# A change to a kernel

A Trainium2 kernel in raw Bass. Each change is traced through the code before it is run; then its result is given, and at the end why.

## The inputs

From the reference program:

~~~python
D_MODEL = 1024
BATCH = 1
SEQ = 256
DEPTH = 1
CHUNK = 64
ATTN_HEADS = 8
ATTN_KV_HEADS = 2
HEAD_DIM = 64
ATTN_WIDTH = ATTN_HEADS * HEAD_DIM
KV_WIDTH = ATTN_KV_HEADS * HEAD_DIM
ATTN_SCALE = HEAD_DIM ** -0.5
IDX_HEADS = 4
IDX_DIM = 64
IDX_ROPE_DIM = 32
IDX_SCALE = (IDX_HEADS ** -0.5) * (IDX_DIM ** -0.5)
IDX_TOPK_MAX = 256
QUERY_BLOCK = 128
POOL_GROUPS = 4
POOL_WINDOWS = (2, 4, 8, 16)
POOL_WIDTH = 512
POOL_GROUP_DIM = POOL_WIDTH // POOL_GROUPS
N_EXPERTS = 32
TOP_K = 4
EXPERT_DIM = D_MODEL
SWIGLU_ALPHA = 1.702
SWIGLU_LIMIT = 7.0
EXPERT_BLOCK = 256
ROPE_THETA = 10000.0
NORM_EPS = 1e-6
IN_SPLITS = (ATTN_WIDTH, KV_WIDTH, KV_WIDTH, IDX_HEADS * IDX_DIM, IDX_DIM, IDX_HEADS, POOL_WIDTH, D_MODEL, D_MODEL)
IN_WIDTH = ATTN_WIDTH + 2 * KV_WIDTH + IDX_HEADS * IDX_DIM + IDX_DIM + IDX_HEADS + POOL_WIDTH + 2 * D_MODEL
kernel_name = "hybrid_dsa_pool_moe_block"
_drawn_inputs = setup_inputs
def setup_inputs(seed: int = 0) -> dict:
    key = jax.random.key(seed)
    ks = jax.random.split(key, 24)
    L = DEPTH
    def normal(k, shape, scale):
        return jax.random.normal(k, shape, jnp.float32) * scale
    x = normal(ks[0], (BATCH, SEQ, D_MODEL), 1.0)
    offsets = jax.random.randint(ks[1], (BATCH, 1), 0, 16, dtype=jnp.int32) * CHUNK
    positions = jnp.arange(SEQ, dtype=jnp.int32)[None, :] + offsets
    return {
        "x": x,
        "positions": positions,
        "norm1_g": 1.0 + normal(ks[2], (L, D_MODEL), 0.05),
        "w_in": normal(ks[3], (L, D_MODEL, IN_WIDTH), D_MODEL ** -0.5),
        "q_norm_g": 1.0 + normal(ks[4], (L, HEAD_DIM), 0.05),
        "k_norm_g": 1.0 + normal(ks[5], (L, HEAD_DIM), 0.05),
        "idx_k_norm_g": 1.0 + normal(ks[6], (L, IDX_DIM), 0.05),
        "idx_k_norm_b": normal(ks[7], (L, IDX_DIM), 0.05),
        "w_branch_attn": normal(ks[8], (L, ATTN_WIDTH, D_MODEL), ATTN_WIDTH ** -0.5),
        "pool_mix_w": normal(ks[9], (L, POOL_GROUPS, POOL_GROUP_DIM, POOL_GROUP_DIM), POOL_GROUP_DIM ** -0.5),
        "pool_scale": 1.0 + normal(ks[10], (L, POOL_WIDTH), 0.05),
        "w_branch_pool": normal(ks[11], (L, POOL_WIDTH, D_MODEL), POOL_WIDTH ** -0.5),
        "w_out": normal(ks[12], (L, D_MODEL, D_MODEL), D_MODEL ** -0.5),
        "norm2_g": 1.0 + normal(ks[13], (L, D_MODEL), 0.05),
        "router_w": normal(ks[14], (L, D_MODEL, N_EXPERTS), D_MODEL ** -0.5),
        "router_b": normal(ks[15], (L, N_EXPERTS), 0.01),
        "w_gate_up": normal(ks[16], (L, N_EXPERTS, D_MODEL, 2 * EXPERT_DIM), D_MODEL ** -0.5),
        "b_gate_up": normal(ks[17], (L, N_EXPERTS, 2 * EXPERT_DIM), 0.02),
        "w_down": normal(ks[18], (L, N_EXPERTS, EXPERT_DIM, D_MODEL), EXPERT_DIM ** -0.5),
        "b_down": normal(ks[19], (L, N_EXPERTS, D_MODEL), 0.02),
    }
def setup_inputs(seed=0):
    import zlib
    import numpy as np
    out = dict(_drawn_inputs(seed))
    spreads = {}
    factors = {'q_norm_g': 2.762, 'b_gate_up': 5.549, 'b_down': 6.459}
    for name, (base, spread) in spreads.items():
        noise = np.random.default_rng([zlib.crc32(name.encode()), seed]).standard_normal(out[name].shape)
        drawn = base * np.exp(spread * noise) if base else spread * noise
        out[name] = __import__('jax').numpy.asarray(drawn.astype(out[name].dtype))
    for name, factor in factors.items():
        out[name] = (out[name] * factor).astype(out[name].dtype)
    return out
~~~

## The kernel

This version passes the check below. Parts that the changes do not touch are left out, as marked.

~~~python
import concourse.bass as bass
from concourse import mybir
from contextlib import ExitStack
P = 128
SEQ = 256
D = 1024
NB = SEQ // P
KC = D // P
HEADS, KV, HD = 8, 2, 64
IH, ID, IROPE = 4, 64, 32
CHUNK = 64
N_SEL = 64
GROUPS, PW = 4, 512
WINDOWS = (2, 4, 8, 16)
E, TOPK = 32, 4
T = 64
PAIRS = E // 2
# ... lines 18 to 24 left out
K_IDENT, K_TRI, K_ONES, K_IOTA, K_INVF = 0, 128, 256, 384, 448
K_W = 480
R_QG, R_KG, R_IG, R_IB, R_RB = 0, 64, 128, 192, 256
R_W = 288
P_G1, P_PS, P_G2 = 0, 8, 12
P_W = 20
GU_SLOTS, DN_SLOTS = 8, 2
# ... lines 32 to 34 left out
EARLY = 5
UW = 4096
HW = 2048
# ... lines 38 to 49 left out
def block_kernel(nc, x_d, pos_d, w_in, w_a, w_b, w_out, mix_d, router_d, w_gu, w_dn, b_dn,
# ... lines 51 to 56 left out
    with ctx:
        def sb(name, width, dt=f32, parts=P):
            return ctx.enter_context(nc.sbuf_tensor(name, [parts, width], dt))
        def sem(name):
            return ctx.enter_context(nc.semaphore(name))
# ... lines 62 to 66 left out
        gu_slot = [slot[s] for s in (0, 1, 6, 7, 3, 9, 4, 8)]
# ... lines 68 to 79 left out
        hT_t, siga_t, sigp_t = (scr[:, HW * j:HW * j + HW] for j in range(3))
        gu_sb, gu1_t = scr[:, 0:1024], scr[:, 1024:2048]
        actT_t, dsb = scr[:, 2048:3072], scr[:, 3072:4096]
# ... lines 83 to 89 left out
        consts = sb("consts", K_W)
        rows = sb("rows", R_W)
        cols = sb("cols", P_W)
        bgu_t = sb("bgu", E * KC * 2)
# ... lines 94 to 98 left out
        rank_t = sb("rank", NB * E)
        g2_t = sb("g2", KC)
        gat_t = sb("gates", NB * E)
        ident = consts[:, K_IDENT:K_IDENT + P]
        tri = consts[:, K_TRI:K_TRI + P]
        ones = consts[:, K_ONES:K_ONES + P]
        iota = consts[:, K_IOTA:K_IOTA + T]
        invf = consts[:, K_INVF:K_INVF + 32]
# ... lines 107 to 121 left out
        gate_t = [[xn_t[:, :], ptb[:, 0:HW]], [half[4], half[5]]]
        wo = [v3(slot[5][:, :], 4), v3(slot[2][:, :], 4)]
        out_w = [wo[0][:, :, 0:512], wo[0][:, :, 512:1024], wo[1][:, :, 0:512], wo[1][:, :, 512:1024]]
        out_t1, out_s1, out_u = v3(xn_t[:, :], 4), v3(sigp_t[:, 0:512], 4), sigp_t[:, 512:1024]
# ... lines 126 to 137 left out
        gu1 = gu1_t.rearrange("p (c g s) -> p c g s", c=KC, g=2)
        actT = [v3(actT_t[:, 512 * e:512 * e + 512], KC) for e in range(2)]
        sg, up1 = v3(gu_sb[:, 0:512], KC), v3(gu_sb[:, 512:1024], KC)
        sel = selb.rearrange("p (b e s) -> p b e s", b=NB, e=2)
# ... lines 142 to 148 stand in the diff
        GATE_BANKS = [[bank[j] for j in (2, 3, 4, 5)], [bank[j] for j in (0, 1, 2, 3)]]
        TB = [bank[6], bank[7]]
        SUM = [[bank[4], bank[0]], [bank[5], bank[1]]]
        GB, DB, TU, XY, SB = bank[0:2], bank[2], [bank[3], bank[6]], bank[4:6], bank[7]
# ... lines 153 to 158 left out
        gu_in = [sem(f"gu_in{s}") for s in range(GU_SLOTS)]
        gu_used = [sem(f"gu_used{s}") for s in range(GU_SLOTS)]
        dn_in = [sem(f"dn_in{j}") for j in range(DN_SLOTS)]
        dn_used = [sem(f"dn_used{j}") for j in range(DN_SLOTS)]
        bgu_in, g2_in, turned_ready, turned_read = sem("bgu_in"), sem("g2_in"), sem("turned_ready"), sem("turned_read")
# ... lines 164 to 166 left out
        rw_in, bd_in = sem("rw_in"), sem("bd_in")
# ... lines 168 to 174 left out
        roped = sem("roped")
        relu_ready, relu_used = sem("relu_ready"), sem("relu_used")
        mixedT_ready = sem("mixedT_ready")
        att_masked, att_exp, prob_ready = sem("att_masked"), sem("att_exp"), sem("prob_ready")
        merged_ready, x2_ready = sem("merged_ready"), sem("x2_ready")
        lg_ready, ex_ready, gates_ready = sem("lg_ready"), sem("ex_ready"), sem("gates_ready")
        n_ready = sem("n_ready")
        chosen_ready = sem("chosen_ready")
        gatesT_ready, gatesT_read = sem("gatesT_ready"), sem("gatesT_read")
        out_done = sem("out_done")
        count_ready, count_read = sem("count_ready"), sem("count_read")
        sel_ready, selg_ready, rank_down = sem("sel_ready"), sem("selg_ready"), sem("rank_down")
        gu_done = [gu_used[3], gu_used[7]]
# ... lines 188 to 195 stand in the diff
        d_done, d_copied = dn_used[1], sem("d_copied")
        JOBS = ["T0", "T1", "S", "X0", "X1", "Y0", "Y1", "Y2", "Y3"]
        done = {j: sem(f"{j}_done") for j in JOBS}
        read = {j: sem(f"{j}_read") for j in JOBS}
        groups = [(C_K, 290), (C_K + 290, 290), (C_Q, 512), (C_POOL, 512),
                  (C_GA, 512), (C_GA + 512, 512), (C_GP, 512), (C_GP + 512, 512)]
        def pre_unit_src(u):
            if u < 16:
                c0, n = groups[u // 2]
                k0 = 4 * (u % 2)
                return w_in[k0 * P:(k0 + 4) * P, c0:c0 + n].rearrange("(k p) n -> p k n", p=P), n * 4
# ... lines 207 to 209 left out
        def gu_src(e, i):
            return w_gu[bass.ds(e * D + i * 2 * P, 2 * P), :].rearrange("(p k) n -> p (k n)", k=2)
# ... lines 212 to 227 left out
        def _(sp):
            def unit_free(u):
                if u < 8 and u % 2 == 1:
                    sp.wait_ge(job_ready, u + 1)
                elif u < 8:
                    sp.wait_ge(unit_used[u], 1)
                elif u < 16:
                    sp.wait_ge(prod_done, N_PROD * (u // 4 - 1))
                elif u in LAST_OF_BRANCH:
# ... lines 237 to 239 left out
            def pre_unit(u):
# ... lines 241 to 245 left out
                elif u >= HALVES:
# ... lines 247 to 250 left out
            def load_gu(i, e):
                sp.dma_start(gu_slot[i][:, :], gu_src(e, i % 4)).then_inc(gu_in[i], 16)
# ... lines 253 to 258 left out
            first = v3(half[0][:, 0:w], 4)
            for h in range(2):
                sp.dma_start(x[:, 0, 512 * h:512 * h + 512], x_d[0:P, 512 * h:512 * h + 512]).then_inc((x_in[0], x_rest)[h], 16)
                sp.dma_start(first[:, 2 * h:2 * h + 2, :], src[:, 2 * h:2 * h + 2, :]).then_inc((weights_begun, unit_in[0])[h], 16)
# ... lines 263 to 267 left out
            sp.sem_inc(gu_in[3], 16)
# ... lines 269 to 283 left out
            sp.dma_start(early[0], gu_src(0, 3)[:, 0:HW]).then_inc(early_in[0], 16)
# ... lines 285 to 287 left out
            def gates_a(expert, used, first=0, end=4):
                for i in range(first, end):
                    sp.wait_ge(gu_used[i], used)
                    load_gu(i, expert)
            def gates_b(expert, used, first=0, end=4):
                for i in range(first, end):
                    sp.wait_ge(gu_used[4 + i], used)
                    load_gu(4 + i, expert + 1)
# ... lines 296 to 299 left out
            def downs_b(expert, used):
                for j in range(DN_SLOTS):
                    sp.wait_ge(dn_used[j], used)
# ... lines 303 to 314 stand in the diff
                gates_a(2 * p, p, 0, ahead)
                downs_a(2 * p - 2, 2 * p - 1)
                gates_a(2 * p, p, ahead, 4)
                gates_b(2 * p, p, 0, ahead)
                downs_b(2 * p - 2, 2 * p)
                gates_b(2 * p, p, ahead, 4)
            sp.wait_ge(n_ready, 1)
            n = sp.value_load(n_t[0:1, 0:1], min_val=PAIRS, max_val=4 * PAIRS)
            downs_a(2 * EARLY - 2, 2 * EARLY - 1)
            with sp.Fori(EARLY - 1, n - 1) as it:
                here, q, q2, q3 = sp.snap(2 * ((it + 1) % PAIRS)), sp.snap(it + 1), sp.snap(2 * it + 2), sp.snap(2 * it + 3)
                gates_a(here, q)
                downs_b(sp.snap(2 * (it % PAIRS)), q2)
                gates_b(here, q)
                downs_a(here, q3)
            last = sp.snap(n + 0)
            sp.wait_ge(gu_used[0], last)
            sp.dma_start(gu_slot[0][:, :], dn_src(E - 1, 0)).then_inc(last_in[0], 16)
            sp.wait_ge(gu_used[1], last)
            for r in range(2):
                sp.dma_start(gu_slot[1][:, HW * r:HW * r + HW], dn_src(E - 1, 1)[:, HW * r:HW * r + HW]).then_inc(last_in[1 + r], 16)
# ... lines 336 to 341 left out
        def _(pool_e):
            pool_e.wait_ge(unit_in[0], 16)
            pool_e.dma_start(consts[:, P:K_W], consts_d[:, P:K_W]).then_inc(small_in, 16)
            pool_e.dma_start(rows[:, :], rows_d.to_broadcast([P, R_W])).then_inc(small_in, 16)
            pool_e.dma_start(posi[:, :], pos_d).then_inc(small_in, 16)
            pool_e.wait_ge(unit_in[2], 16)
            pool_e.dma_start(bands_t, bands_d).then_inc(late_in, 16)
            pool_e.dma_start(mixw, mix_d.rearrange("g c d -> c g d")).then_inc(late_in, 16)
            pool_e.dma_start(bgu_t[:, :], bgu_d).then_inc(bgu_in, 16)
            for k in range(2):
# ... lines 352 to 362 stand in the diff
                act.wait_ge(ms_ready, which)
                nc.scalar.activation(small[:, col:col + n], small[:, col:col + n], ACT.Sqrt).then_inc(root_ready, 1)
            act.dma_start(ident, consts_d[:, 0:P]).then_inc(ident_in, 16)
            act.dma_start(cols[:, :], cols_d).then_inc(cols_in, 16)
            for s in (*gu_copied, act_ready, d_copied, d_copied, read["T0"], read["T1"], read["S"]):
# ... lines 368 to 378 left out
            def job(j, dst):
                for b in range(NB):
# ... lines 381 to 383 left out
                    nc.scalar.activation(dst[:, b, :], src, ACT.Copy, scale=small[:, 128 + b:129 + b]).then_inc(job_read, 1)
            def copy_p1(g, gate):
                act.wait_ge(prod_done, N_PROD * g + 1)
                nc.scalar.activation(gate[:, 0, 0:512], GATE_BANKS[g][0][:, :], ACT.Copy).then_inc(p1_copied, 1)
            def gate_rest(g, gate, b, half, count):
                act.wait_ge(prod_read, N_SUM * g + count)
                t = gate[:, b, 512 * half:512 * half + 512]
                nc.scalar.activation(t, t, ACT.Sigmoid, scale=small[:, 128 + b:129 + b]).then_inc(gate_done, 1)
            def tcopy(j, dst, n=BANK, func=ACT.Copy):
# ... lines 393 to 408 left out
            tcopy(TJ_KI, kiT_t[:, :], SEQ)
# ... lines 410 to 441 left out
            nc.scalar.activation(out_u, bank[0][:, :], ACT.Copy).then_inc(p1_copied, 1)
            tcopy(TJ_M + 2, hT[:, 0:4, P:2 * P])
            for b in range(NB):
# ... lines 445 to 448 left out
                act.wait_ge(xn_ready, NB + 2 * b + 1)
                nc.scalar.activation(xn[:, b, :], x[:, b, :], ACT.Copy, scale=small[:, 128 + b:129 + b]).then_inc(xn_ready, 1)
            for b in range(NB):
# ... lines 452 to 459 stand in the diff
                nc.scalar.activation(gu_sb[:, 0:512], GB[0][:, :], ACT.Copy).then_inc(gu_copied[0], 1)
            def sigmoid(count):
                act.wait_ge(clipped, count)
                nc.scalar.activation(sg, gu1[:, :, 0, :], ACT.Sigmoid, scale=ALPHA).then_inc(sig_ready, 1)
            def copy_d(e, count):
                act.wait_ge(d_done, count)
                nc.scalar.activation(dsb[:, 512 * e:512 * e + 512], DB[:, :], ACT.Copy).then_inc(d_copied, 1)
            def pair(q, q1, q2, q3, last):
                act.wait_ge(done["S"], q)
                nc.scalar.activation(selgT, SB[:, :], ACT.Copy).then_inc(read["S"], 1)
                copy_gu(1, q, q2)
                sigmoid(q2)
                copy_d(0, q2)
                if not last:
                    copy_gu(0, q1, q3)
                    sigmoid(q3)
                    copy_d(1, q3)
            copy_gu(0, 1, 1)
            sigmoid(1)
# ... lines 479 to 485 stand in the diff
            nc.scalar.activation(dsb[:, 512:1024], DB[:, :], ACT.Copy).then_inc(last_copied, 1)
            for b in range(NB):
                act.wait_ge(sum_done, 2 * b + 1)
                nc.scalar.activation(x[:, b, 0:512], SUM[b][0][:, :], ACT.Copy).then_inc(out_ready[0], 1)
        @block.vector
        def _(dve):
# ... lines 492 to 502 left out
            def gained(j, c0, b, gain):
                dve.wait_ge(t_ready, j + 1)
                g = cols[:, gain + c0:gain + c0 + 4].unsqueeze(2).to_broadcast([P, 4, P])
                V.tensor_tensor(hT[:, c0:c0 + 4, b * P:b * P + P], v3(TB[j % 2][:, :], 4), g, ALU.mult).then_inc(t_read[j % 2], 1)
            for j in range(4):
                dve.sem_inc(read[f"Y{j}"], 3)
# ... lines 509 to 553 left out
            q4 = qq.rearrange("p b (h n) -> p b h n", h=HEADS)
# ... lines 555 to 592 left out
            rope(k4, [kdup[:, :, :, 0:64], kdup[:, :, :, 64:128]], KV, 32, 1).then_inc(roped, 1)
            dve.wait_ge(roped, 1)
# ... lines 595 to 600 left out
            V.tensor_copy(kd4[:, :, 1, IROPE:], ki3[:, :, IROPE:]).then_inc(roped, 1)
            dve.wait_ge(roped, 2)
            rope(qi4, [qi4], IH, 16, 2).then_inc(roped, 1)
            dve.wait_ge(roped, 3)
# ... lines 605 to 611 left out
            rope(q4, [q4], HEADS, 32, 1).then_inc(roped, 1)
            dve.wait_ge(roped, 4)
# ... lines 614 to 654 left out
            for b in range(NB):
                nk = P * (b + 1)
                per = BANK // nk
                first = TJ_S0 if b == 0 else TJ_S1
                if b == 1:
                    dve.wait_ge(t_ready, TJ_X + 4)
                for j in range(HEADS // per):
                    dve.wait_ge(t_ready, first + j + 1)
                    h0 = 4 * (j // 2) + j % 2 if b == 1 else j
                    V.scalar_tensor_tensor(out=att[b][:, h0:h0 + 2 * per - 1:2, :], in0=v3(TB[(first + j) % 2][:, :], per),
                                           scalar=SCALE, in1=pen[:, b, 0:nk].unsqueeze(1).to_broadcast([P, per, nk]),
                                           op0=ALU.mult, op1=ALU.add).then_inc(t_read[(first + j) % 2], 1)
# ... lines 667 to 674 left out
            def take_pooled(j):
                dve.wait_ge(t_ready, TJ_POOL + j + 1)
                V.tensor_tensor(pooledT[:, 2 * j:2 * j + 2, :], v3(TB[(TJ_POOL + j) % 2][:, :], 2),
                                cols[:, P_PS + 2 * j:P_PS + 2 * j + 2].unsqueeze(2).to_broadcast([P, 2, SEQ]),
# ... lines 679 to 705 left out
            def out_part(i):
# ... lines 707 to 717 left out
                elif i >= 2:
# ... lines 719 to 742 left out
                V.tensor_tensor(out, a, b, op).then_inc(out_sums_ready, 1)
            def out_add(*which):
                x11, x12, x21, x22 = x[:, 0, 0:512], x[:, 0, 512:1024], x[:, 1, 0:512], x[:, 1, 512:1024]
                u4 = sigp_t[:, 0:512]
# ... lines 747 to 761 stand in the diff
                dve.wait_ge(xn_ready, NB + 2 * b + 1)
                root_and_reciprocal(128 + b, 1, 1.0 / D, 4 + b)
                j = TJ_R[b]
                dve.wait_ge(t_ready, j + 1)
                V.scalar_tensor_tensor(out=lgp[:, b, 0:E], in0=TB[j % 2][:, 0:E], scalar=small[:, 128 + b:129 + b],
                                       in1=rows[:, R_RB:R_RB + E], op0=ALU.mult, op1=ALU.add).then_inc(t_read[j % 2], 1)
                dve.wait_ge(t_read[j % 2], j // 2 + 1)
                step(V.max(out=tops[:, 8 * b:8 * b + 8], in_=lgp[:, b, 0:E]))
                step(V.memset(tops[:, 8 * b + TOPK:8 * b + 8], PAD))
                step(V.match_replace(out=rwork[:, b, :], in_to_replace=tops[:, 8 * b:8 * b + 8], in_values=lgp[:, b, :], imm_value=REPL))
                V.tensor_scalar(msk[:, b, :], rwork[:, b, 0:E], -3.395e38, None, ALU.is_lt).then_inc(chosen_ready, 1)
                V.tensor_scalar(small[:, 190 + b:191 + b], tops[:, 8 * b:8 * b + 1], -1.0, None, ALU.mult).then_inc(lg_ready, 1)
                dve.wait_ge(chosen_ready, b + 1)
            for i in range(3):
                out_sum(i)
# ... lines 777 to 792 stand in the diff
            V.tensor_copy(first_cnt, TB[j % 2][:, P:P + E])
            V.tensor_scalar(first_off, TB[j % 2][:, P:P + E], BIG_RANK, None, ALU.add).then_inc(t_read[j % 2], 1)
            dve.wait_ge(t_read[j % 2], j // 2 + 1)
# ... lines 796 to 799 left out
            out_add(10)
# ... lines 801 to 805 left out
            V.tensor_tensor(rank[:, 1, :], TB[j % 2][:, 0:E], notm[:, 1, :], ALU.add).then_inc(t_read[j % 2], 1)
# ... lines 807 to 812 left out
            V.tensor_tensor(first_cnt, TU[0][:, 0:E], first_cnt, ALU.add).then_inc(count_read, 1)
# ... lines 814 to 821 left out
            def make_gates():
# ... lines 823 to 826 left out
                V.tensor_tensor(gat, gex, small[:, 220:222].unsqueeze(2).to_broadcast([P, NB, E]), ALU.mult).then_inc(gates_ready, 1)
                dve.wait_ge(gates_ready, 1)
            def take_xgT(count):
                for h in range(2):
                    dve.wait_ge(done[f"X{h}"], count)
                    g = g2_t[:, 4 * h:4 * h + 4].unsqueeze(2).to_broadcast([P, 4, P])
                    V.tensor_tensor(xgT[:, 4 * h:4 * h + 4, :], v3(XY[h][:, :], 4), g, ALU.mult).then_inc(read[f"X{h}"], 1)
            def scale_gates(p, sels, made, made2, turned):
                dve.wait_ge(sel_ready, sels)
                if turned is not None:
                    dve.wait_ge(done["S"], turned)
                for b in range(NB):
                    g = gat[:, b, bass.ds(2 * p, 2)].unsqueeze(2).unsqueeze(2).to_broadcast([P, 2, 2, T])
# ... lines 840 to 845 left out
                dve.wait_ge(done["X1"], made)
# ... lines 847 to 849 left out
            def swiglu(e, expert, cnt, cnt1):
                for h in range(2):
                    dve.wait_ge(done[f"T{h}"], cnt)
                    bias = bgu[:, bass.ds(expert, 1), 4 * h:4 * h + 4, :].rearrange("p e c g -> p (e c) g")
                    V.tensor_tensor(gu1[:, 4 * h:4 * h + 4, :, :], v4(TU[h][:, :], 4, 2),
                                    bias.unsqueeze(3).to_broadcast([P, 4, 2, T]), ALU.add).then_inc(read[f"T{h}"], 1)
                for h in range(2):
                    dve.wait_ge(read[f"T{h}"], cnt1)
# ... lines 858 to 867 left out
            def add_to_x(count):
                for j in range(4):
                    b, h = j // 2, j % 2
                    dve.wait_ge(done[f"Y{j}"], count)
                    V.tensor_tensor(x[:, b, 512 * h:512 * h + 512], XY[h][:, :], x[:, b, 512 * h:512 * h + 512],
                                    ALU.add).then_inc(read[f"Y{j}"], 1)
            def pair(here, after, after2, sels, q, q1, q2, q3, q4, first, last):
                if not first:
                    add_to_x(q2)
                copy_gu(1, q)
                if not last:
                    take_xgT(q1)
                swiglu(1, 2 * here + 1, q2, q3)
                if not last:
                    add_to_x(q3)
                    copy_gu(0, q1)
                    swiglu(0, 2 * after, q3, q4)
                    scale_gates(after, sels, q1, q4, q)
                    make_sel(after2)
# ... lines 887 to 892 left out
            dve.wait_ge(turned_ready, 1)
            V.tensor_copy(bgu_t[:, :].rearrange("p (e j k g) -> p e j k g", e=E, j=2, k=4),
                          DB[:, :].rearrange("p (k e j g) -> p e j k g", k=4, e=E, j=2)).then_inc(turned_read, 1)
            dve.wait_ge(turned_read, 1)
# ... lines 897 to 907 left out
        def _(pe):
            MM = nc.tensor.matmul
            for j in range(DN_SLOTS):
                pe.sem_inc(dn_used[j], 1)
            for j in range(4):
                pe.sem_inc(done[f"Y{j}"], 2)
# ... lines 914 to 920 left out
            def transposes(j, srcs):
                dst = t_job(j)
                for k, s in enumerate(srcs):
                    ins = nc.tensor.transpose(dst[:, k * P:k * P + P], s, ident)
# ... lines 925 to 933 left out
            def free_banks(j):
                if j == BJ_WB:
                    pe.wait_ge(prod_read, N_SUM)
                elif j == BJ_WB + 1:
                    pe.wait_ge(prod_read, N_SUM + 5)
                elif j == BJ_WA:
                    pe.wait_ge(prod_read, 2 * N_SUM)
                elif j >= 3:
                    pe.wait_ge(job_read, 2 * (j - 2))
            def projection(j, between=None, under={}):
                free_banks(j)
                n = groups[j][1]
                for half in range(2):
# ... lines 947 to 952 left out
                    for b in range(NB):
                        for k in range(4):
# ... lines 955 to 959 left out
                            ins = MM(bank[PAIR[j][b]][:, 0:n], hT[:, kc, b * P:b * P + P], w[:, k, :],
                                     start=kc == 0, stop=kc == KC - 1)
                            if between is not None and (half, b, k) == (0, 0, 2):
                                between()
                        if between is not None and (half, b) == (0, 0):
                            short_read(pe, TJ_X + 3)
                        elif between is not None and (half, b) == (0, 1):
# ... lines 967 to 971 left out
            def branch(b, j0, u0, nk, lhs, between=()):
                j = j0 + b
                free_banks(j)
                for k in range(nk):
                    for at, call in between:
# ... lines 977 to 980 left out
                    for h in range(2):
                        ins = MM(bank[PAIR[j][h]][:, :], lhs[:, k, b * P:b * P + P], w[:, k % 2, 512 * h:512 * h + 512],
# ... lines 983 to 988 left out
            for _ in range(4):
                MM(bank[5][:, 0:256], zeros[:, 0:P], zeros, start=True, stop=True)
            pe.wait_ge(ident_in, 16)
            def turn_x(b):
# ... lines 993 to 1006 stand in the diff
            for j in range(1, 4):
                projection(j)
            def turn_k():
                pe.wait_ge(roped, 1)
                transposes(TJ_K, [kdup[:, b, kv, :] for b in range(NB) for kv in range(KV)])
            def turn_qi():
                pe.wait_ge(roped, 3)
# ... lines 1014 to 1016 left out
            def index_scores(b):
# ... lines 1018 to 1021 left out
                for i in range(2):
                    for par in range(2):
                        r = 64 * par
                        ins = MM(dst[par][:, i * nk:i * nk + nk], qiT[r:r + 64, i, b * P:b * P + P], kiT_t[r:r + 64, 0:nk],
# ... lines 1026 to 1028 left out
            def turn_q(b):
                pe.wait_ge(roped, 4)
                transposes(TJ_Q + b, [qq[:, b, P * g:P * g + P] for g in range(4)])
            def scores(b, pair):
# ... lines 1033 to 1035 left out
                j = (TJ_S0, TJ_S1)[b] + 2 * pair
                dst = [t_job(j + par) for par in range(2)]
                for i in range(per):
                    for par in range(2):
                        h = 4 * pair + par + 2 * i
                        r = 64 * par
                        ins = MM(dst[par][:, i * nk:i * nk + nk], qT[r:r + 64, h // 2, b * P:b * P + P], kT[r:r + 64, h // 4, 0:nk],
# ... lines 1043 to 1049 left out
            def mix(j):
# ... lines 1051 to 1053 left out
                for i in range(2):
                    g = 2 * j + i
                    MM(dst[:, i * SEQ:i * SEQ + P], pool[:, 0, g * P:g * P + P], bands[:, g, 0, :], start=True, stop=True)
                    MM(dst[:, i * SEQ + P:(i + 1) * SEQ], pool[:, 0, g * P:g * P + P], bands[:, g, 1, :], start=True, stop=False)
                    ins = MM(dst[:, i * SEQ + P:(i + 1) * SEQ], pool[:, 1, g * P:g * P + P], bands[:, g, 2, :], start=False, stop=True)
                ins.then_inc(t_ready, 1)
            def pooled(j):
                short_read(pe, TJ_MIX + 2)
                dst = t_job(TJ_POOL + j)
                for i in range(2):
                    g = 2 * j + i
                    ins = MM(dst[:, i * SEQ:(i + 1) * SEQ], mixw[:, g, :], mixedT[:, g, :], start=True, stop=True)
                ins.then_inc(t_ready, 1)
            def attended(b):
                short_read(pe, TJ_P1 + 4)
                dst = t_job(TJ_O + b)
                for kv in range(KV):
                    for par in range(2):
                        for kb in range(b + 1):
                            h0 = 4 * kv + par
                            ins = MM(dst[64 * par:64 * par + 64, kv * 2 * P:(kv + 1) * 2 * P],
# ... lines 1075 to 1135 left out
            def router(b, g, last):
# ... lines 1137 to 1143 left out
                for k in range(4):
                    ins = MM(TB[j % 2][:, 0:E], hT[:, 4 * g + k, 0:P], rw[:, 4 * g + k, :],
                             start=not last and k == 0, stop=last and k == 3)
                if last:
                    ins.then_inc(t_ready, 1)
            def ranks(b):
                pe.wait_ge(chosen_ready, b + 1)
                dst = t_job(TJ_RANK[b])
                if b == 0:
                    MM(dst[:, 0:E], tri, msk[:, b, :], start=True, stop=True)
                    MM(dst[:, P:P + E], ones, msk[:, b, :], start=True, stop=True).then_inc(t_ready, 1)
                else:
                    MM(dst[:, 0:E], tri, msk[:, b, :], start=True, stop=True).then_inc(t_ready, 1)
                    MM(TU[0][:, 0:E], ones, msk[:, b, :], start=True, stop=True).then_inc(count_ready, 1)
            def gather_first(h):
                pe.wait_ge(sel_ready, 1)
                pe.wait_ge(xn_ready, 2 * NB)
                for k in range(4):
                    c0 = (4 * h + k) // 2 * 2 * P + k % 2
                    MM(XY[h][:, k * P:k * P + P], xn[:, 0, c0:c0 + 2 * P - 1:2], selb[:, 0:P], start=k == 0, stop=False)
            def gather_rest():
                pe.wait_ge(sel_ready, 2)
                pe.wait_ge(xn_ready, 3 * NB)
                for h in range(2):
                    for k in range(4):
                        c0 = (4 * h + k) // 2 * 2 * P + k % 2
                        ins = MM(XY[h][:, k * P:k * P + P], xn[:, 1, c0:c0 + 2 * P - 1:2], selb[:, P:2 * P], start=False, stop=k == 3)
                    ins.then_inc(done[f"X{h}"], 1)
            def out_projection(under):
# ... lines 1173 to 1175 left out
                def product(i, acc, lhs, rhs):
                    for k in range(4):
                        for call in under.get(4 * i + k, ()):
                            call()
                        ins = MM(acc[:, :], lhs[:, k, :], rhs[:, k, :], start=k == 0, stop=k == 3)
# ... lines 1181 to 1203 left out
                            22: [lambda: turn_x2(0, (1,))], 24: [lambda: router(0, 1, True)],
                            26: [lambda: turn_x2(1, (1,))], 27: [lambda: ranks(0)]})
            router(1, 1, False)
            turn_x2(1, (0,))
# ... lines 1208 to 1236 stand in the diff
            def scatter_a(b, q1, q3, q4, with_bias):
                if b == 0:
                    pe.wait_ge(d_copied, q3)
# ... lines 1240 to 1253 stand in the diff
                    for b in range(NB):
                        src = selgb[b][:, e * P:e * P + P]
                        ins = nc.tensor.transpose(SB[:, SEQ * e + b * P:SEQ * e + b * P + P], src, ident)
                ins.then_inc(done["S"], 1)
            def gate_up(e, landed, copied, taken, between, first=False):
                for h in range(2):
                    pe.wait_ge(gu_copied[h], copied)
                for k in range(KC):
# ... lines 1262 to 1268 stand in the diff
                        if k % 2 == 0:
                            pe.wait_ge(gu_in[s], landed)
                        w = gu_slot[s][:, HW * (k % 2):HW * (k % 2) + HW]
                    for h in range(2):
                        for g in range(2):
                            c0 = D * g + 512 * h
                            ins = MM(GB[h][T * g:T * g + T, :], xgT[:, k, T * e:T * e + T],
# ... lines 1276 to 1283 stand in the diff
            def turn(copied, freed):
                for h in range(2):
                    pe.wait_ge(gu_copied[h], copied)
                    pe.wait_ge(read[f"T{h}"], freed)
                    for k in range(4):
                        c0 = 512 * h + k
                        ins = nc.tensor.transpose(TU[h][:, k * P:k * P + P], gu_sb[:, c0:c0 + 4 * P - 3:4], ident)
                    ins.then_inc(done[f"T{h}"], 1)
            def down(e, j, landed, acted, copied):
# ... lines 1293 to 1296 left out
                for k in range(4):
                    c = 4 * j + k
                    for h in range(2):
                        ins = MM(DB[T * h:T * h + T, :], actT[e][:, c, :],
                                 v3(dn_slot[j][:, :], 4)[:, k, 512 * h:512 * h + 512], start=c == 0, stop=c == KC - 1)
                ins.then_inc(dn_used[j], 1)
            def x_in_sums(added):
                for j in range(4):
                    pe.wait_ge(read[f"Y{j}"], added)
                for b in range(NB):
                    MM(SUM[b][0][:, :], ident, x[:, b, 0:512], start=True, stop=False)
            def add_to_sums(e, b, turned, copied):
                if e == 0:
                    pe.wait_ge(read["S"], turned)
                    pe.wait_ge(d_copied, copied)
                for h in range(2):
                    ins = MM(SUM[b][h][:, :], selgT[T * h:T * h + T, SEQ * e + b * P:SEQ * e + b * P + P],
                             dsb[T * h:T * h + T, 512 * e:512 * e + 512], start=e == 0 and h == 1, stop=e == 1)
                    if e == 1:
                        ins.then_inc(sum_done, 1)
            def last_down(last_acted):
                pe.wait_ge(act_ready, last_acted)
                pe.wait_ge(d_copied, last_acted)
                for c in range(KC):
                    if c % 4 == 0 or c == 6:
                        pe.wait_ge(last_in[(0, 1, 2)[c // 4 + c // 6]], 16)
                    for h in range(2):
# ... lines 1324 to 1347 stand in the diff
                    add_to_sums(0, 0, q1, q3)
                else:
                    down(1, 0, dn_b, q3, q3)
# ... lines 1351 to 1368 stand in the diff
def constant_tables():
    import numpy as np
    t = np.zeros((P, K_W), np.float32)
    t[:, K_IDENT:K_IDENT + P] = np.eye(P)
    t[:, K_TRI:K_TRI + P] = np.triu(np.ones((P, P)), 1)
# ... lines 1374 to 1376 left out
    bands = np.zeros((GROUPS, SEQ, SEQ), np.float32)
    for g, w in enumerate(WINDOWS):
        for s in range(SEQ):
# ... lines 1380 to 1384 left out
def kernel(**inputs):
# ... lines 1386 to 1390 left out
    consts, bands = constant_tables()
    rows = np.concatenate([a[k].reshape(-1) for k in ("q_norm_g", "k_norm_g", "idx_k_norm_g", "idx_k_norm_b", "router_b")])
    cols = np.concatenate([a["norm1_g"].reshape(KC, P).T, a["pool_scale"].reshape(GROUPS, P).T,
                           a["norm2_g"].reshape(KC, P).T], axis=1)
    bgu = a["b_gate_up"].reshape(E, 2, KC, P).transpose(3, 0, 2, 1).reshape(P, E * KC * 2)
    arrays = {
        "x": a["x"].reshape(SEQ, D), "positions": a["positions"].reshape(NB, P).T, "w_in": a["w_in"].reshape(D, IN_W),
        "w_branch_attn": a["w_branch_attn"].reshape(512, D), "w_branch_pool": a["w_branch_pool"].reshape(512, D),
        "w_out": a["w_out"].reshape(D, D), "pool_mix_w": a["pool_mix_w"].reshape(GROUPS, P, P),
        "router_w": a["router_w"].reshape(D, E), "w_gate_up": a["w_gate_up"].reshape(E * D, 2 * D),
        "w_down": a["w_down"].reshape(E * D, D), "b_down": a["b_down"].reshape(E, D),
        "consts": consts, "bands": bands, "rows": rows.reshape(1, R_W), "cols": cols, "bgu": bgu,
# ... lines 1403 to 1406 left out
    out = nc.dram_tensor("out_dram", (SEQ, D), mb.dt.float32, kind="ExternalOutput").ap()
    block_kernel(nc, *args, out)
    r = run_bass_kernel_spmd(nc, [arrays], core_ids=[0])
    return r.results[0]["out_dram"].reshape(1, SEQ, D)
~~~

## The check

Each version is built for the chip and then run in the instruction-level simulator with its race detector on. The run must end, and the outputs must be finite and agree with the reference within bounds. A version can fail by a data race, a semaphore race, a deadlock, NaN or inf, wrong values, a read of memory that it has not written, or a refusal by the build. The simulator fills memory that was never written with NaN and refuses most reads of bytes that still belong to an earlier tile.

## Change 1, to the kernel above

~~~diff
--- before.py
+++ after.py
@@ -142,7 +142,7 @@
         selg = [t.rearrange("p (e d s) -> p e d s", e=2, d=2) for t in selgb]
         rank, gat = v3(rank_t[:, :], NB), v3(gat_t[:, :], NB)
         bgu = bgu_t[:, :].rearrange("p (e c g) -> p e c g", e=E, c=KC)
-        bd_sb, gatesT = dsb[0:2 * E, 512:1024], consts[0:2 * E, K_TRI:K_TRI + SEQ]
+        bd_sb, gatesT = rows[:, 0:256], consts[:, K_TRI:K_TRI + SEQ]
         rw = v3(selgT[:, 0:KC * E], KC)
         bank = [ctx.enter_context(nc.psum_tensor(f"bank{j}", [P, BANK], f32)) for j in range(8)]
         PAIR = [(0, 1), (2, 3), (4, 5), (0, 1), (4, 5), (0, 1), (2, 3), (4, 5)]
@@ -188,8 +188,8 @@
         gu_copied = [sem(f"gu_copied{h}") for h in range(2)]
         clipped = sem("clipped")
         last_in = [sem(f"last_in{r}") for r in range(3)]
-        first_used, first_in = sem("first_used"), sem("first_in")
-        early_in, early_used = [sem(f"early_in{k}") for k in range(2)], sem("early_used")
+        first_used, first_in = [sem(f"first_used{e}") for e in range(2)], [sem(f"first_in{e}") for e in range(2)]
+        early_in = [sem(f"early_in{k}") for k in range(2)]
         last_copied, sum_done, out_ready = sem("last_copied"), sem("sum_done"), [sem(f"out_ready{h}") for h in range(2)]
         sig_ready, act_ready = sem("sig_ready"), sem("act_ready")
         up_ready, prod_ready = sem("up_ready"), sem("prod_ready")
@@ -303,12 +303,15 @@
                     load_dn(j, expert + 1)
             sp.wait_ge(t_ready, TJ_R[1] + 1)
             sp.dma_start(early[1], gu_src(0, 3)[:, HW:UW]).then_inc(early_in[1], 16)
-            sp.wait_ge(first_used, 1)
-            sp.dma_start(gu_slot[0][:, 0:HW], gu_src(2, 0)[:, 0:HW]).then_inc(first_in, 16)
-            sp.wait_ge(gu_used[0], 1)
-            sp.dma_start(gu_slot[0][:, HW:UW], gu_src(2, 0)[:, HW:UW]).then_inc(gu_in[0], 16)
+            def first_slot(e):
+                sp.wait_ge(first_used[e], 1)
+                sp.dma_start(gu_slot[4 * e][:, 0:HW], gu_src(2 + e, 0)[:, 0:HW]).then_inc(first_in[e], 16)
+                sp.wait_ge(gu_used[4 * e], 1)
+                sp.dma_start(gu_slot[4 * e][:, HW:UW], gu_src(2 + e, 0)[:, HW:UW]).then_inc(gu_in[4 * e], 16)
+            first_slot(0)
             gates_a(2, 1, 1, 3)
-            gates_b(2, 1)
+            first_slot(1)
+            gates_b(2, 1, 1, 4)
             downs_b(0, 2)
             for p in range(2, EARLY):
                 ahead = EARLY - p
@@ -352,11 +355,11 @@
                 for m in range(2):
                     pool_e.dma_start(g2_t[64 * m:64 * m + 64, k:KC:2],
                                      cols_d[k:P:2, P_G2 + m:P_G2 + KC:2], allow_slow_non_contiguous=True).then_inc(g2_in, 16)
+            pool_e.wait_ge(roped, 4)
+            for j in range(4):
+                pool_e.dma_start(bd_sb[E * j:E * j + E, :], b_dn[:, 256 * j:256 * j + 256]).then_inc(bd_in, 16)
             pool_e.wait_ge(merged_ready, NB)
             pool_e.dma_start(rw, router_d.rearrange("(k p) e -> p k e", p=P)).then_inc(rw_in, 16)
-            pool_e.wait_ge(early_used, 1)
-            for h in range(2):
-                pool_e.dma_start(bd_sb[E * h:E * h + E, :], b_dn[:, 512 * h:512 * h + 512]).then_inc(bd_in, 16)
         @block.scalar
         def _(act):
             def root(col, n, which):
@@ -452,8 +455,6 @@
                 act.wait_ge(lg_ready, b + 1)
                 nc.scalar.activation(rex[:, b, :], lgp[:, b, 0:E], ACT.Exp,
                                      bias=small[:, 190 + b:191 + b]).then_inc(ex_ready, 1)
-            act.wait_ge(gatesT_ready, 1)
-            nc.scalar.activation(gatesT, SB[0:2 * E, 0:SEQ], ACT.Copy).then_inc(gatesT_read, 1)
             def copy_gu(e, through, acted):
                 act.wait_ge(gu_done[e], through)
                 act.wait_ge(act_ready, acted)
@@ -479,7 +480,12 @@
             pair(1, 2, 2, 3, False)
             act.wait_ge(n_ready, 1)
             n = act.value_load(n_t[0:1, 0:1], min_val=PAIRS, max_val=4 * PAIRS)
-            with act.Fori(1, n - 1) as it:
+            with act.Fori(1, EARLY - 1) as it:
+                pair(act.snap(it + 1), act.snap(it + 2), act.snap(2 * it + 2), act.snap(2 * it + 3), False)
+            act.wait_ge(gatesT_ready, 1)
+            nc.scalar.activation(gatesT, SB[:, 0:SEQ], ACT.Copy).then_inc(gatesT_read, 1)
+            pair(EARLY, EARLY + 1, 2 * EARLY, 2 * EARLY + 1, False)
+            with act.Fori(EARLY, n - 1) as it:
                 pair(act.snap(it + 1), act.snap(it + 2), act.snap(2 * it + 2), act.snap(2 * it + 3), False)
             pair(n, None, act.snap(2 * n), act.snap(2 * n + 1), True)
             act.wait_ge(d_done, act.snap(2 * n + 1))
@@ -747,15 +753,15 @@
                 p2, p6, p5, p3, p7, p4 = (bank[k][:, :] for k in (1, 3, 2, 4, 5, 0))
                 for i in which:
                     product, out, a, b = [(1, x11, out_u, x11), (2, x11, p2, x11), (4, out_u, p6, out_u), (4, u4, p5, out_u),
-                                          (4, x12, u4, x12), (4, x22, u4, x22), (5, x12, p3, x12), (6, x22, p7, x22),
-                                          (6, out_u, p7, out_u), (6, x21, out_u, x21), (7, x21, p4, x21)][i]
+                                          (4, x12, u4, x12), (4, x22, u4, x22), (4, x21, out_u, x21), (5, x12, p3, x12),
+                                          (6, x22, p7, x22), (6, x21, p7, x21), (7, x21, p4, x21)][i]
                     dve.wait_ge(prod_done, OUT_PROD + product)
                     if i == 0:
                         dve.wait_ge(p1_copied, 3)
                     else:
                         dve.wait_ge(out_added, i)
                     V.tensor_tensor(out, a, b, ALU.add).then_inc(out_added, 1)
-                    if i in (1, 6, 7, 10):
+                    if i in (1, 7, 8, 10):
                         dve.wait_ge(out_added, i + 1)
                         dve.sem_inc(x2_ready, 1)
             def choose(b):
@@ -777,16 +783,16 @@
             out_add(0, 1)
             out_sum(3)
             out_part(3)
-            out_add(2, 3, 4, 5)
+            out_add(2, 3)
             gained(TJ_H2[0][0], 0, 0, P_G2)
-            out_add(6)
+            out_add(4, 5, 6, 7)
             gained(TJ_H2[0][1], 4, 0, P_G2)
             step(V.memset(lgp[:, :, E:E + 8], PAD))
-            out_add(7)
+            out_add(8)
             choose(0)
             step(V.tensor_scalar(notm[:, 0, :], msk[:, 0, :], -BIG_RANK, BIG_RANK, ALU.mult, ALU.add))
             gained(TJ_H2[1][1], 4, 0, P_G2)
-            out_add(8, 9)
+            out_add(9)
             j = TJ_RANK[0]
             dve.wait_ge(t_ready, j + 1)
             step(V.tensor_tensor(rank[:, 0, :], TB[j % 2][:, 0:E], notm[:, 0, :], ALU.add))
@@ -993,14 +999,15 @@
                 for g in range(2):
                     pe.wait_ge(x_rest if (b, g) == (0, 1) else x_in[b], 16)
                     transposes(TJ_X + 2 * b + g, [x[:, b, (4 * g + k) * P:(4 * g + k + 1) * P] for k in range(4)])
-            def turn_biases():
+            def turn_biases(ks):
                 pe.wait_ge(bgu_in, 16)
-                for k in range(4):
+                for k in ks:
                     for g in range(4):
                         ins = MM(DB[32 * g:32 * g + 32, k * P:k * P + P], ident[:, k::4],
                                  bgu_t[:, :].rearrange("p (e j c g) -> p e j c g", e=E, j=2, c=4)[:, :, :, g, :],
                                  start=True, stop=True)
-                ins.then_inc(turned_ready, 1)
+                if 3 in ks:
+                    ins.then_inc(turned_ready, 1)
             turn_x(0)
             short_read(pe, TJ_X + 1)
             projection(0, lambda: turn_x(1))
@@ -1208,29 +1215,36 @@
             gather_first(0)
             router(1, 0, True)
             gather_first(1)
+            turn_biases((0, 1))
             ranks(1)
-            def gather(count, freed):
+            turn_biases((2, 3))
+            def gather(count, freed, pieces=((0, (0, 1, 2, 3)), (1, (0, 1, 2, 3)))):
                 pe.wait_ge(sel_ready, count)
-                for h in range(2):
+                for h, ks in pieces:
                     pe.wait_ge(read[f"Y{2 + h}"], freed)
-                for h in range(2):
-                    for k in range(4):
+                for h, ks in pieces:
+                    for k in ks:
                         c0 = (4 * h + k) // 2 * 2 * P + k % 2
                         for b in range(NB):
                             ins = MM(XY[h][:, k * P:k * P + P], xn[:, b, c0:c0 + 2 * P - 1:2], selb[:, b * P:b * P + P],
                                      start=b == 0, stop=b == NB - 1)
-                    ins.then_inc(done[f"X{h}"], 1)
-            def gates_turned():
+                        if k == 3:
+                            ins.then_inc(done[f"X{h}"], 1)
+            def gates_turned(count):
                 pe.wait_ge(gates_ready, 1)
+                pe.wait_ge(read["S"], count)
                 for b in range(NB):
-                    for h in range(2):
-                        ins = MM(SB[E * h:E * h + E, b * P:b * P + P], gat[:, b, :], ident, start=True, stop=True)
+                    for j in range(4):
+                        ins = MM(SB[E * j:E * j + E, b * P:b * P + P], gat[:, b, :], ident, start=True, stop=True)
                 ins.then_inc(gatesT_ready, 1)
             def scatter(e, b, freed, with_bias=False):
                 for h in range(2):
                     pe.wait_ge(read[f"Y{h}"] if b == 1 else read[f"X{h}"] if e == 0 else read[f"Y{2 + h}"], freed)
                     if with_bias:
-                        MM(XY[h][:, :], gatesT[E * h:E * h + E, b * P:b * P + P], bd_sb[E * h:E * h + E, :], start=True, stop=False)
+                        for r in range(2):
+                            j = 2 * h + r
+                            MM(XY[h][:, 256 * r:256 * r + 256], gatesT[E * j:E * j + E, b * P:b * P + P],
+                               bd_sb[E * j:E * j + E, :], start=r == 0, stop=False)
                 for h in range(2):
                     MM(XY[h][:, :], selgT[T * h:T * h + T, SEQ * e + b * P:SEQ * e + b * P + P],
                        dsb[T * h:T * h + T, 512 * e:512 * e + 512], start=not with_bias, stop=True).then_inc(done[f"Y{2 * b + h}"], 1)
@@ -1240,14 +1254,16 @@
                     pe.wait_ge(read["S"], q1)
                     if with_bias:
                         pe.wait_ge(gatesT_read, 1)
-                        pe.wait_ge(bd_in, 32)
+                        pe.wait_ge(bd_in, 64)
                 scatter(0, b, q1 if b == 0 else q4, with_bias)
             def scatter_b(b, q, q2, q3):
                 if b == 0:
                     pe.wait_ge(d_copied, q2)
                     pe.wait_ge(read["S"], q)
                 scatter(1, b, q2 if b == 0 else q3)
-            def gates_by_slot(count, count2):
+            def gates_by_slot(count, count2, with_bias):
+                if with_bias:
+                    pe.wait_ge(gatesT_read, 1)
                 pe.wait_ge(selg_ready, count2)
                 pe.wait_ge(read["S"], count)
                 for e in range(2):
@@ -1262,7 +1278,7 @@
                     s = 4 * e + k // 2
                     if e == 0 and k % 4 == 0:
                         pe.wait_ge(read[f"X{k // 4}"], taken)
-                    if first and k >= 6:
+                    if first and e == 0 and k >= 6:
                         pe.wait_ge(early_in[k - 6], 16)
                         w = early[k - 6]
                     else:
@@ -1276,8 +1292,8 @@
                                      w[:, c0:c0 + 512], start=k == 0, stop=k == KC - 1)
                     if k % 2 == 1:
                         ins.then_inc(gu_used[s], 1)
-                    if first and k in (0, 6):
-                        ins.then_inc(first_used if k == 0 else early_used, 1)
+                    if first and k == 0:
+                        ins.then_inc(first_used[e], 1)
                     for at, call in between:
                         if k == at:
                             call()
@@ -1324,24 +1340,33 @@
                         ins = MM(DB[T * h:T * h + T, :], actT[1][:, c, :],
                                  v3(gu_slot[c // 4][:, :], 4)[:, c % 4, 512 * h:512 * h + 512], start=c == 0, stop=c == KC - 1)
                 ins.then_inc(dn_used[1], 1)
-            def pair(count, turn_no, first, last):
+            def pair(count, turn_no, first=False, last=False, with_bias=False):
                 q, q1 = count(turn_no + 0), count(turn_no + 1)
                 q2, q3, q4 = count(2 * turn_no), count(2 * turn_no + 1), count(2 * turn_no + 2)
                 in1, in2 = count(16 * turn_no), count(16 * turn_no + 16)
                 dn_a, dn_b = count(32 * turn_no), count(32 * turn_no + 16)
-                between = [(4, lambda: gates_by_slot(q, q2))]
-                if not first:
+                between = [(4, lambda: gates_by_slot(q, q2, with_bias))]
+                if with_bias:
+                    between = [(2, lambda: gates_turned(q))] + between
+                if first:
+                    between = [(0, lambda: turn(q2, q))] + between
+                else:
                     between = [(1, lambda: scatter_b(0, q, q2, q3)), (3, lambda: scatter_b(1, q, q2, q3))] + between
                 if last:
                     between.append((6, lambda: x_in_sums(q3)))
-                else:
+                elif not first:
                     between.append((6, lambda: gather(count(turn_no + 2), q3)))
-                gate_up(1, in1, q2, None, between)
+                gate_up(1, in1, q2, None, between, first=first)
+                if first:
+                    pe.wait_ge(turned_read, 1)
                 down(0, 0, dn_a, q2, q2)
                 turn(q3, q2)
                 down(0, 1, dn_a, q2, q2)
+                if first:
+                    gather(3, q3, ((0, (2, 3)), (1, (0, 1, 2, 3))))
+                    pe.wait_ge(first_in[0], 16)
                 if not last:
-                    gate_up(0, in2, q3, q1, [(1, lambda: scatter_a(0, q1, q3, q4, first)), (3, lambda: scatter_a(1, q1, q3, q4, first))])
+                    gate_up(0, in2, q3, q1, [(1, lambda: scatter_a(0, q1, q3, q4, with_bias)), (3, lambda: scatter_a(1, q1, q3, q4, with_bias))])
                 if last:
                     add_to_sums(0, 1, q1, q3)
                     last_down(q3)
@@ -1351,18 +1376,20 @@
                     turn(q4, q3)
                     down(1, 1, dn_b, q3, q3)
             gather_rest()
-            gate_up(0, 16, 1, 1, [(3, gates_turned), (5, turn_biases)], first=True)
+            gate_up(0, 16, 1, 1, [], first=True)
+            gather(3, 3, ((0, (0, 1)),))
             short_read(pe, TJ_RANK[1] + 1)
             pe.wait_ge(count_read, 1)
-            turn(2, 1)
-            pe.wait_ge(turned_read, 1)
-            pe.wait_ge(first_in, 16)
-            pair(int, 1, True, False)
+            pair(int, 1, first=True)
+            pe.wait_ge(first_in[1], 16)
             pe.wait_ge(n_ready, 1)
             n = pe.value_load(n_t[0:1, 0:1], min_val=PAIRS, max_val=4 * PAIRS)
-            with pe.Fori(2, n) as it:
-                pair(pe.snap, it, False, False)
-            pair(pe.snap, n, False, True)
+            with pe.Fori(2, EARLY) as it:
+                pair(pe.snap, it)
+            pair(int, EARLY, with_bias=True)
+            with pe.Fori(EARLY + 1, n) as it:
+                pair(pe.snap, it)
+            pair(pe.snap, n, last=True)
             pe.wait_ge(last_copied, 1)
             for b in range(NB):
                 add_to_sums(1, b, None, None)
~~~

### Trace

1. The hunks in order.
 - `bd_sb` becomes `rows[:, 0:256]`; `gatesT` becomes all 128 partitions of `consts` columns 128 to 384.
 - `first_used` and `first_in` become pairs; `early_used` goes.
 - sp: `first_slot(e)` loads slots 0 and 4 in halves.
 - Pool: four `bd_sb` DMAs after `roped` 4, `bd_in` reaching 64.
 - Act: the gatesT copy of SB moves to just before pair EARLY (5), and the loop is split.
 - DVE: `out_add` list and calls are reordered, with `x2_ready` at 1, 7, 8, 10.
 - PE: `turn_biases` is split and moved before and after `ranks(1)`; `gather` takes pieces; `gates_turned` fills four quadrants of SB; the bias matmul is in halves; gatesT waits move; the first `turn` moves into `gate_up(1)`; the bias moves to pair 5.

2. `rows[:, 0:256]` covers R_QG to R_IB (0 to 256); R_RB starts at 256, so the router's read `rows[:, R_RB:R_RB + E]` is untouched. Does the DMA overwrite a gain still needed? Pool waits `roped` 4, incremented by `rope(q4, ...)`, the last rope. The line applying the q gain is left out, but it feeds that rope on the same DVE stream. Each DMA moves `[32, 256]`, and the reader waits 64 = 4 x 16, so no partial count is trusted.

3. Mapping of the bias. Partition group j holds `b_dn[:, 256j:256j+256]`. With `j = 2 * h + r` the result goes to `XY[h]` columns 256r, which is output column 512h + 256r = 256j. `start=r == 0` clears bits over the whole bank (the Trainium skill's PSUM page), M = 128 covering four quadrants, so r = 1 overwrites its clear columns; the selgT matmul then has `start=not with_bias` and adds. Values agree.

4. Operand legality: lhsT and rhs both start at partition 32j, up to 96, K = 32. The skill's tensor page allows 0/32/64/96 for rows and output columns. But r = 0 and r = 1 use different row tiles (32j) and write the same bank, `XY[h]`, back to back. The same skill says two TensorE writes from different row tiles of one tiling mode into one bank and quadrant raise a collision on the chip. Does this fail the check? On the instruction stream both are one engine's queue, and matmuls start and complete in program order. Whether the simulator models the concurrency of row tiles is not stated. This stays open as a risk.

5. `gates_turned(q)` at pair 5, k = 2: waits `gates_ready` 1 and `read["S"]` 5. `read["S"]` has one initial increment plus act pairs 1 to 4, which makes 5. It writes SB, increments `gatesT_ready`; act, sitting before `pair(EARLY, ...)`, copies and increments `gatesT_read`; at k = 4 `gates_by_slot` waits for that before overwriting SB. Four outputs at partitions 32j with M = 32 fill the 128 partitions that act reads.

6. Can act's early wait starve PE before k = 2? `gate_up(1)` in pair 5 needs both `gu_copied` semaphores at 10; act pair 4's `copy_gu(0, q1, q3)` supplies `gu_copied[0]`. `scatter_b(0)` at k = 1 needs `d_copied` 10: two initial plus eight from four pairs. Its `read["Y2"]` and `read["Y3"]` come from the DVE's previous pair. No cycle. `tri` and `ones` under gatesT are read last by `ranks`, long before in PE order; iota starts at 384.

7. Loop counts: act runs 1, then 2 to 4 (`Fori(1, 4)`), 5, then 6 to n-1, then n. PE runs 1, 2 to 4, 5, 6 to n-1, n. n is at least 16, so both agree and the bias is added once.

8. `first_slot(1)`: `gate_up(1)` with `first=True` increments `first_used[1]` after k = 0, which read columns 0 to HW of slot 4; that half is overwritten by `gu_src(3, 0)`. The second half waits `gu_used[4]` 1. PE waits `first_in[1]` before pair 2 and `gu_in[4]` 32 in it. Slot 0: `first_in[0]` precedes pair 1's `gate_up(0)`, with `gu_in[0]` 32 inside. `early` stays limited by `e == 0`. `gates_b(2, 1, 1, 4)` skips the slot already loaded.

9. `out_add`: the old order formed out_u + p7 and then added it to x21; the new one adds out_u at 6 and p7 at 9. `u4` at 3 reads out_u after 2, and nothing changes out_u after. x12 finishes at 7, x22 at 8, x21 at 10, which matches the `x2_ready` list and its order. Sums differ only by rounding.

10. `turn_biases((0, 1))` writes bank 2, read by `out_add(3)` as p5. It follows `gather_first`, which waits `sel_ready` 1. The line making that is left out, but it needs `rank[:, 0, :]`, after `out_add(2, 3)` on the DVE. Banks 4 and 5 under `gather_first` were last read at items 7 and 9, before that rank as well. `turned_ready` fires on the k = 3 matmul, after all sixteen in PE order; `turned_read` is waited before `down(0, 0)` writes DB.

11. Early gather: `gather(3, 3, ((0, (0, 1)),))` writes bank 4 after `gate_up(0)` has waited `read["X0"]` and `read["X1"]` 1; `read["Y2"]` starts at 3. The rest comes after `down(0, 1)`, and done X0 and X1 each increment once, at k = 3. No scatter touches XY between, as `scatter_b` is absent in the first pair.

12. Is `sel_ready` 3 available before the first `turn`? If the DVE made it after `swiglu(0)`, PE and DVE would wait on each other. The DVE start lines are left out. `take_xgT(1)` and `make_gates` must stand before `wait_ge(turned_ready, 1)`, since the old PE needed both before turning the biases; whether `make_sel` stands with them cannot be read.

13. Pair 1 with the late gather: DVE does `copy_gu(1, 1)` and then `take_xgT(2)`. PE's `turn(3, 2)` needs only both copies and `swiglu(0)`'s reads, and `down(0, *)` needs act_ready 2 from `swiglu(0)`. PE therefore reaches the gather without `swiglu(1)`. Act's `sigmoid(2)` waits harmlessly.

14. First `turn(2, 1)` at k = 0 of `gate_up(1)`: TU banks 3 and 6 are freed by `count_read` and `short_read`, waited before the pair. `gates_by_slot` on bank 7 waits `selg_ready` 2, after `gates_ready` and so after the rank reads.

15. Weighing: no printed line gives a failure. The riskiest new access is the reuse of SB in pair 5, closed by `pe.wait_ge(gatesT_read, 1)` in `gates_by_slot`. Two doubts remain: the row tiles sharing a bank in step 4, and the unseen position of `make_sel` in step 12. The forecast is a pass.

Verdict before the run: it passes the check (chance of passing: 75 in 100).

### Result

The version failed with a data race.

~~~text
PsumBankConflict: PSUM bank conflict (core 0): PE WRITE(bank4) and the earlier PE WRITE(bank4) both use PSUM bank 4, partitions 0-31, and nothing orders them: the earlier instruction is PE instruction #1071 and engine PE is only synchronized with PE instructions through #1062. PSUM collision: two Tensor Engine matmuls from different row tiles (stationary operands at SBUF partitions 0 and 32, tiling mode 32x128) write the same PSUM bank quadrant (partitions 0-127 and 0-127) without ordering. The PE array runs different row tiles of one tiling mode concurrently; on trn2 this is NRT error 1004 (PSUM_COLLISION) at 4 or more fp32 columns per matmul and silently wrong sums at 1-2 columns.
Prior Instruction I-2598 :  PE Matmult wait:S[X0_read]>=6 out=[dt.float32@bank4_set:[[512, 128], [1, 256]]] in=[dt.float32@rows_set:[[288, 32], [1, 256]], dt.float32@consts_set+128:[[480, 32], [1, 128]]] start_tensor_calc=True stop_tensor_calc=False tile_size=(32, 128) tile_position=(0, 0) 
Current Instruction I-2599 :  PE Matmult out=[dt.float32@bank4_set+256:[[512, 128], [1, 256]]] in=[dt.float32@rows_set+9216:[[288, 32], [1, 256]], dt.float32@consts_set+15488:[[480, 32], [1, 128]]] start_tensor_calc=False stop_tensor_calc=False tile_size=(32, 128) tile_position=(32, 0) 
~~~

## Trying a fix

Step 4 found this fault: I-2598 and I-2599 are its r = 0 and r = 1, row positions 0 and 32, in `XY[0]`, bank 4. The `h` = 1 halves repeat the slip. A repair must make each r = 1 wait for its r = 0 to complete.

~~~diff
--- before.py
+++ after.py
@@ -190,5 +190,5 @@
         last_in = [sem(f"last_in{r}") for r in range(3)]
         first_used, first_in = [sem(f"first_used{e}") for e in range(2)], [sem(f"first_in{e}") for e in range(2)]
-        early_in = [sem(f"early_in{k}") for k in range(2)]
+        early_in, bias_half = [sem(f"early_in{k}") for k in range(2)], sem("bias_half")
         last_copied, sum_done, out_ready = sem("last_copied"), sem("sum_done"), [sem(f"out_ready{h}") for h in range(2)]
         sig_ready, act_ready = sem("sig_ready"), sem("act_ready")
@@ -1244,6 +1244,9 @@
                         for r in range(2):
                             j = 2 * h + r
-                            MM(XY[h][:, 256 * r:256 * r + 256], gatesT[E * j:E * j + E, b * P:b * P + P],
-                               bd_sb[E * j:E * j + E, :], start=r == 0, stop=False)
+                            ins = MM(XY[h][:, 256 * r:256 * r + 256], gatesT[E * j:E * j + E, b * P:b * P + P],
+                                     bd_sb[E * j:E * j + E, :], start=r == 0, stop=False)
+                            if r == 0:
+                                ins.then_inc(bias_half, 1)
+                                pe.wait_ge(bias_half, 2 * b + h + 1)
                 for h in range(2):
                     MM(XY[h][:, :], selgT[T * h:T * h + T, SEQ * e + b * P:SEQ * e + b * P + P],
~~~

The r = 0 matmul itself increments `bias_half`, so the wait ends only on its completion. Pair EARLY runs once and reaches counts 1 to 4 over `b` and `h`; each later increment follows the previous wait, so none races. The selgT matmuls still follow 32-row ones directly, as in the passing version. The new semaphore adds no circular wait. Accumulation flags are unchanged; a later fault hidden behind this one is the main risk. Chance of passing: 86 in 100.

The patched version passed the check.

The run confirms that ordering the halves on completion ends the conflict, and that steps 6 and 12 hid no deadlock; a chip was not tried. The patch cures the fault and keeps the change, but each wait also holds back later TensorE work on the other bank, an overlap given up. "A repair must make each r = 1 wait" is too strong: the removed bias line needed no wait, having one 32-row tile per bank.

## Why change 1 failed

The rule is in the message and in the Trainium skill's PSUM page: different row tiles of one mode may not write one bank and quadrant at once, and software has to keep them apart. Before the change, the operands `gatesT[E * h:...]` and `bd_sb[E * h:...]` gave each bank `XY[h]` a single 32-row tile. The message gives error 1004 on trn2 at 4 or more fp32 columns per matmul, and each of these writes 256, so the unpatched version would likely raise it on a chip (not run).

The trace in hindsight. Step 4 went wrong in its weighing. It had the pair and the collision rule, then set against them "both are one engine's queue, and matmuls start and complete in program order". In-order completion does not stop overlap: the skill's tensor page shows different row tiles starting about 4 ns apart.

The step left open whether the simulator models this, although the chip rule was already decided by K = 32, the partition starts 32j and the shared `XY[h]`. An open collision with no wait between the writes should have made the forecast a failure.

Step 3's "Values agree" holds only if the r = 0 and r = 1 writes are ordered. Step 15 named the reuse of SB as the riskiest access, which was the wrong place. Its "no printed line gives a failure" is false, since the bias matmuls in `scatter` are printed. The recounted numbers stand: `read["S"]` 5, `d_copied` 10 and `bd_in` 64. Step 12's doubt about `make_sel` was no fault, as the patched version ran to its end.

To carry over. When matmuls with K below 128 read operands at different start partitions, list the row tile and the PSUM bank of each output. When two row tiles of one mode write a shared quadrant of one bank, the first write must be known complete before the second starts, by a wait, a chain of waits or an explicit drain, or they have to be kept apart, as by separate banks; sharing the TensorE queue is not enough.
